# A change to a kernel

A Trainium2 kernel in Tile. Each change is traced through the code before it is run; then its result is given, and at the end why.

## The inputs

From the reference program:

~~~python
D_MODEL = 1024
BATCH = 1
SEQ = 256
DEPTH = 4
GRID_W = 64
CTX_LEN = 256
N_MIXERS = 3
D_FF = 4 * D_MODEL
RMS_EPS = 1e-6
ROPE_BASE = 10000.0
Q_BLOCK = 128
FOURIER_GROUPS = 4
DIFF_HEADS = D_MODEL // 128
DIFF_HEAD_DIM = D_MODEL // (2 * DIFF_HEADS)
DIFF_V_DIM = 2 * DIFF_HEAD_DIM
MLA_HEADS = 16
MLA_NOPE_DIM = 64
MLA_ROPE_DIM = 32
MLA_V_DIM = 64
MLA_Q_RANK = 256
MLA_KV_RANK = 128
MLA_DOWN = MLA_Q_RANK + MLA_KV_RANK + MLA_ROPE_DIM
N_FOURIER = (DEPTH + 2) // 3
N_DIFF = (DEPTH + 1) // 3
N_MLA = DEPTH // 3
DEPTH_2 = 2
N_META = 16
BLOCK = 128
EPS = 1e-6
D_INNER = 2 * D_MODEL
SSD_HEAD_DIM = 64
SSD_HEADS = D_INNER // SSD_HEAD_DIM
SSD_GROUPS = 8
SSD_HEADS_PER_GROUP = SSD_HEADS // SSD_GROUPS
SSD_STATE = 128
CONV_WIDTH = 4
CONV_DIM = D_INNER + 2 * SSD_GROUPS * SSD_STATE
ATTN_HEAD_DIM = 64
ATTN_Q_HEADS = D_MODEL // ATTN_HEAD_DIM
ATTN_KV_HEADS = ATTN_Q_HEADS // 4
ATTN_REP = ATTN_Q_HEADS // ATTN_KV_HEADS
D_ATTN = ATTN_Q_HEADS * ATTN_HEAD_DIM
def setup_inputs(seed=0):
    out = dict(first_inputs(seed))
    for name, value in second_inputs(seed + 1).items():
        if name != "x":
            out[name + "_2"] = value
    return out
def setup_inputs(seed=0):
    import zlib
    import numpy as np
    out = dict(_drawn_inputs(seed))
    spreads = {}
    factors = {'fourier_b': 4.533,
     'diff_lambda_q1': 8.0,
     'diff_subln_g': 4.603,
     'mla_q_norm_g': 8.0,
     'mla_kv_norm_g': 8.0,
     'norm1_g_2': 2.787,
     'b_gate_2': 8.0,
     'conv_b_2': 6.111,
     'd_skip_2': 30.722,
     'ssd_norm_g_2': 4.14,
     'q_norm_g_2': 8.0,
     'k_norm_g_2': 8.0,
     'sinks_2': 8.0}
    for name, (base, spread) in spreads.items():
        noise = np.random.default_rng([zlib.crc32(name.encode()), seed]).standard_normal(out[name].shape)
        drawn = base * np.exp(spread * noise) if base else spread * noise
        out[name] = jnp.asarray(drawn.astype(out[name].dtype))
    for name, factor in factors.items():
        out[name] = (out[name] * factor).astype(out[name].dtype)
    return out
~~~

## The kernel

This version passes the check below. Parts that the changes do not touch are left out, as marked.

~~~python
import math
from contextlib import ExitStack
from types import SimpleNamespace
import numpy as np
import concourse.bass as bass
import concourse.tile as tile
from concourse import mybir
F32 = mybir.dt.float32
F32R = mybir.dt.float32r
I32 = mybir.dt.int32
AF = mybir.ActivationFunctionType
ALU = mybir.AluOpType
AX = mybir.AxisListType
P = 128
# ... lines 15 to 17 left out
NL = 256
# ... lines 19 to 105 left out
def prep(inp):
    f = {k: np.asarray(v) for k, v in inp.items()}
    o = dict(_constants())
    o["xtok"] = np.concatenate([f["x"][0], f["ctx"][0]], axis=0).reshape(4, P, 2, 512).transpose(0, 2, 1, 3)
# ... lines 110 to 130 left out
    wq, wk, wv = np.split(f["diff_w_qkv"][0], 3, axis=1)
    o["diff_w"] = np.concatenate(
        [_units(w, 8, 256)[:, 0] for w in (wk, wv, wq, f["diff_w_o"][0])])
    lam = np.stack([f["diff_lambda_q1"][0], f["diff_lambda_k1"][0],
                    f["diff_lambda_q2"][0], f["diff_lambda_k2"][0]])
    o["lam"] = np.ascontiguousarray(np.broadcast_to(lam.reshape(1, 256), (P, 256)))
    mv = [f["diff_subln_g"][0].reshape(P, 1), _vecT(f["mla_q_norm_g"][0]),
          _vecT(f["mla_kv_norm_g"][0])]
    o["mixv"] = np.ascontiguousarray(np.concatenate(mv, axis=1))
    wd = f["mla_w_down"][0]
    wd = np.concatenate([wd[:, :384]] + [wd[:, 384:416]] * 4, axis=1)
    o["mla_wd"] = _units(wd, 8, 256)[:, 0]
    wq = f["mla_w_uq"][0].reshape(256, 16, 96)
    wq = np.concatenate([wq[:, :, 64:].reshape(256, 512), wq[:, :, :64].reshape(256, 1024)], axis=1)
    o["mla_wuq"] = _units(wq, 2, 768)[:, 0]
    wkv = f["mla_w_ukv"][0].reshape(P, 16, 2, 64).transpose(0, 2, 1, 3).reshape(P, 2048)
    o["mla_wukv"] = np.ascontiguousarray(wkv)
    o["mla_wo"] = _units(f["mla_w_o"][0], 8, 256)[:, 0]
    pm = _rot_perm()
    qcols = np.empty((8, 2, 64), np.int64)
    for t in range(8):
        for h in range(2):
            qh = (2 * (t // 4) + h) * 4 + t % 4
            qcols[t, h] = qh * 64 + np.arange(64)
    arows = qcols.reshape(-1)
    qperm = qcols[:, :, pm].reshape(-1)
    kperm = (np.arange(4)[:, None] * 64 + pm[None, :]).reshape(-1)
    u, v2, dtw, wdn, wad, wo2, up, dn = [], [], [], [], [], [], [], []
    for l in range(DEPTH2):
        w = f["w_in_2"][l]
        z, xbc, dt, q, k, v, gt = np.split(w, [2048, 6144, 6176, 7200, 7456, 7712], axis=1)
        cols = []
        for g in range(8):
            cols += [xbc[:, 256 * g:256 * g + 256], xbc[:, 2048 + 128 * g:2176 + 128 * g],
                     xbc[:, 3072 + 128 * g:3200 + 128 * g], z[:, 256 * g:256 * g + 256]]
        big = np.concatenate(cols + [k[:, kperm], q[:, qperm], v, gt], axis=1)
        u.append(_units(big, 8, 256)[:, 0])
        dtw.append(_units(dt, 8, 32)[0, 0])
        wdn.append(_units(f["w_ssd_down_2"][l], 8, 256))
        wad.append(_units(f["w_attn_down_2"][l][arows], 8, 256)[:, 0])
        wo2.append(_units(f["w_o_2"][l], 8, 256)[:, 0])
        up.append(_units(f["w_mlp_up_2"][l], 8, 256)[:, 0])
        dn.append(_units(f["w_mlp_down_2"][l], 8, 256).swapaxes(0, 1))
        cw = f["conv_w_2"][l].reshape(4, 32, P).transpose(2, 1, 0).reshape(P, 128)
        cb = _vecT(f["conv_b_2"][l])
        dtb = np.broadcast_to(f["dt_bias_2"][l], (P, 32))
        al = np.broadcast_to(f["a_log_2"][l], (P, 32))
        dsk = _vecT(np.repeat(f["d_skip_2"][l], 64))
        sg = _vecT(f["ssd_norm_g_2"][l])
        qg = np.tile(f["q_norm_g_2"][l][pm], 2).reshape(P, 1)
        kg = np.tile(f["k_norm_g_2"][l][pm], 2).reshape(P, 1)
        bg = _vecT(f["b_gate_2"][l])
        sk = np.broadcast_to(f["sinks_2"][l][(qcols[:, :, 0] // 64).reshape(-1)], (P, 16))
        v2.append(np.concatenate([cw, cb, dtb, al, dsk, sg, qg, kg, bg, sk], axis=1))
    o["w_in"] = np.stack(u)
    o["w_dt"] = np.stack(dtw)
    o["w_sd"] = np.stack(wdn)
    o["w_ad"] = np.stack(wad)
    o["w_o2"] = np.stack(wo2)
    o["w_up"] = np.stack(up)
    o["w_dn"] = np.stack(dn)
    o["vec2"] = np.ascontiguousarray(np.stack(v2))
    o["metaT"] = np.ascontiguousarray(
        f["meta_tokens_2"].T.reshape(KT, P, NMETA).transpose(1, 0, 2)).reshape(P, KT * NMETA)
    mm = np.zeros((P, 16), np.float32)
    mm[:16] = o.pop("mmask")
    o["mmask"] = mm
    for name, parts in PACKS.items():
        o[name] = np.concatenate([o.pop(k) for k, _ in parts], axis=1)
    return {k: np.ascontiguousarray(v) for k, v in o.items()}
PACKS = {
    "k0": [("ident", 128), ("cT", 16), ("mod_b", 192), ("mixv", 4), ("gains", 120), ("metaT", 128)],
    "mixc": [("rope_d", 512), ("rope_m", 512), ("lam", 256)],
    "k2": [("tri", 144), ("stri", 128), ("hsel", 32), ("rot", 544), ("amask", 416), ("mmask", 16),
           ("last16", 1), ("rsel", 6), ("odd", 1)],
# ... lines 206 to 216 stand in the diff
V2 = dict(cw=0, cb=128, dtb=160, al=192, dsk=224, sg=240, qg=256, kg=257, bg=258, sk=274)
class Body:
    def __init__(self, ctx, tc, I, out, upto=None, dump=None):
        self.ctx, self.tc, self.nc, self.I, self.out = ctx, tc, tc.nc, I, out
        self.upto, self.dump = upto, dump
        self.n = 0
    def nm(self, s):
        self.n += 1
        return f"{s}_{self.n}"
    def pool(self, name, bufs=1, psum=False, ctx=None):
        kw = dict(space=bass.MemoryType.PSUM) if psum else {}
        return (ctx or self.ctx).enter_context(self.tc.tile_pool(name=name, bufs=bufs, **kw))
    def consts(self, name, pool, eng, late=False):
        parts = PACKS[name]
        t = pool.tile([P, sum(n for _, n in parts)], F32, name=name)
        d = eng.dma_start(t, self.I[name])
        if late:
            self.tc.keep_in_program_order(d)
        res, c = {}, 0
        for k, n in parts:
            res[k] = t[:, c:c + n]
            c += n
        return res
    def mm(self, cols=512):
        return self.ps.tile([P, 512], F32, tag="mm", name=self.nm("mm"))
    def aux(self):
        return self.pa.tile([P, 512], F32, tag="aux", name=self.nm("aux"))
    def sm(self, cols, tag=None):
        if tag:
            return self.sp.tile([P, 24], F32, tag=tag, name=self.nm(tag), bufs=2)[:, :cols]
        t = self.sp.tile([P, 16], F32, tag="sm", name=self.nm("sm"))
        return t[:, :cols]
    def g(self, dt=F32):
        return self.gp.tile([P, self.gcols], dt, tag="g", name=self.nm("g"))
    def raw(self, ap, cols):
        r = self.wr.tile([P, 2048], F32, tag="raw", name=self.nm("raw"))
        self.nc.sync.dma_start(r[:, :cols], ap)
        return r
    def loadw(self, ap, kt, c, by="c"):
        nc = self.nc
        n = kt * c
        r = self.raw(ap, n)[:, :n].rearrange("p (k c) -> p k c", c=c)
        halves = []
        for i in range(2):
            if by == "c":
                v, hk, hc = r[:, :, i * c // 2:(i + 1) * c // 2], kt, c // 2
            else:
                v, hk, hc = r[:, i * kt // 2:(i + 1) * kt // 2, :], kt // 2, c
            hi = self.wh.tile([P, 1024], F32R, tag="whi", name=self.nm("whi"))
            lo = self.wl.tile([P, 1024], F32R, tag="wlo", name=self.nm("wlo"))
            hi = hi[:, :hk * hc].rearrange("p (k c) -> p k c", c=hc)
            lo = lo[:, :hk * hc].rearrange("p (k c) -> p k c", c=hc)
            nc.scalar.copy(hi, v)
            nc.vector.tensor_tensor(out=lo, in0=v, in1=hi.bitcast(F32), op=ALU.subtract)
            halves.append((hi, lo))
        if by == "c":
            def get(part, k, c0, c1):
                i = c0 // (c // 2)
                return halves[i][part][:, k, c0 - i * c // 2:c1 - i * c // 2]
        else:
            def get(part, k, c0, c1):
                i = k // (kt // 2)
                return halves[i][part][:, k - i * kt // 2, c0:c1]
        return get
    def mm3(self, ps, w, c0, c1, xs, first=True, last=True):
        mm = self.nc.tensor.matmul
        n = len(xs)
        for k in range(n):
            mm(ps, w(0, k, c0, c1), xs[k][0], start=first and k == 0, stop=False)
            mm(ps, w(0, k, c0, c1), xs[k][1], start=False, stop=False)
        for k in range(n):
            mm(ps, w(1, k, c0, c1), xs[k][0], start=False, stop=last and k == n - 1)
    def linear(self, aps, xs, n, evac, m0=0):
        for u, ap in enumerate(aps):
            w = self.loadw(ap, 8, 256)
            for j in range(2):
                ps = self.mm()
                self.mm3(ps[:, :n], w, j * P, j * P + P, xs)
                evac(m0 + 2 * u + j, ps)
                yield
    def linear_k(self, aps, xs, n, evac, m0=0):
        mm = self.nc.tensor.matmul
        ns = n if isinstance(n, list) else [n] * 2 * len(aps)
        ws = [self.loadw(ap, 8, 256) for ap in aps]
        pss = [self.mm() for _ in range(2 * len(aps))]
        for k in range(8):
            for i, ps in enumerate(pss):
                w = ws[i // 2]
                c0 = (i % 2) * P
                n = ns[i]
                mm(ps[:, :n], w(0, k, c0, c0 + P), xs[k][0][:, :n], start=k == 0, stop=False)
                mm(ps[:, :n], w(0, k, c0, c0 + P), xs[k][1][:, :n], start=False, stop=False)
                mm(ps[:, :n], w(1, k, c0, c0 + P), xs[k][0][:, :n], start=False, stop=k == 7)
            if k < 7:
                yield
# ... lines 312 to 317 stand in the diff
        a, b, lag, q = self.pp
        due = 0.0
        for it in items:
            q.append((it, a(*it)))
            due += rate
            while due >= 1.0:
                next(fill, 0)
                due -= 1.0
            if len(q) > lag:
                it, r = q.pop(0)
                b(*it, r)
    def pipe_end(self, fill, rate):
        a, b, lag, q = self.pp
        while q:
            for _ in range(int(rate)):
                next(fill, 0)
            it, r = q.pop(0)
            b(*it, r)
    def pair(self, n):
        if 2 * n <= self.gcols:
            t = self.g(F32R)
            return t[:, :n], t[:, n:2 * n]
        return self.g(F32R)[:, :n], self.g(F32R)[:, :n]
    def split(self, src):
        nc = self.nc
        n = src.shape[-1]
        hi, lo = self.pair(n)
        nc.scalar.copy(hi, src)
        nc.vector.tensor_tensor(out=lo, in0=src, in1=hi.bitcast(F32), op=ALU.subtract)
        return hi, lo
    def rstd_of(self, ss, dst, scale, eps=None):
        nc = self.nc
        p, n = dst.shape
        wide = n > 32
        tt, ts, stt = nc.vector.tensor_tensor, nc.vector.tensor_scalar, nc.vector.scalar_tensor_tensor
        v, t = [self.tp.tile([P, 512 if wide else 32], F32, tag=w if wide else u, name=self.nm(u), bufs=2)[:p, :n]
                for u, w in (("rv", "t"), ("rt", "t2"))]
        with self.tc.high_priority(AHEAD):
            vs = v.rearrange("p (b j) -> p b j", j=ss.shape[2]) if len(ss.shape) == 3 else v
            if eps is None:
                ts(out=vs, in0=ss, scalar1=scale, scalar2=EPS, op0=ALU.mult, op1=ALU.add)
            else:
                stt(out=vs, in0=ss, scalar=scale, in1=eps, op0=ALU.mult, op1=ALU.add)
            ts(out=dst.bitcast(I32), in0=v.bitcast(I32), scalar1=-0.5, scalar2=float(0x5F3759DF),
               op0=ALU.mult, op1=ALU.add)
            for _ in range(3):
                tt(out=t, in0=dst, in1=dst, op=ALU.mult)
                stt(out=t, in0=t, scalar=-0.5, in1=v, op0=ALU.mult, op1=ALU.mult)
                stt(out=dst, in0=t, scalar=1.5, in1=dst, op0=ALU.add, op1=ALU.mult)
    def blocks(self, n):
        return (n + P - 1) // P
    def rows(self, cols):
        t = self.rp.tile([P, 32], F32, tag="r", name=self.nm("r"))
        return t[:, :cols]
    def colsum(self, ss, sqs, ones, n):
        for g in range(self.blocks(n)):
            c0 = min(g * P, n - P)
            for i, sq in enumerate(sqs):
                self.nc.tensor.matmul(ss[:, g], sq[:, c0:c0 + P], ones, start=i == 0, stop=i == len(sqs) - 1)
    def rowsum(self, ss, j, nj, sqs, sel, n):
        w = sel[:, 96 - 32 * j:224 - 32 * j]
        for i, sq in enumerate(sqs):
            self.nc.tensor.matmul(ss[:, :n], w, sq[:, :n], start=j == 0 and i == 0,
                                  stop=j == nj - 1 and i == len(sqs) - 1)
    def turn(self, ss, n, wins=None):
        rows = P
        wins = wins or [min(g * P, n - P) for g in range(self.blocks(n))]
        nb = len(wins)
        t = self.tp.tile([P, 272], F32, tag="rs", name=self.nm("rs"), bufs=1)
        self.nc.scalar.copy(t[:rows, :n], ss[:rows, :n])
        pt = self.aux()
        for g, c0 in enumerate(wins):
            self.nc.tensor.transpose(pt[:, rows * g:rows * g + rows], t[:rows, c0:c0 + P], self.ident[:rows, :rows])
        return pt[:, :rows * nb].rearrange("p (b r) -> p b r", r=rows)
    def row_roots(self, ss, n, scale):
# ... lines 393 to 424 left out
    def sumsq(self, xs, n):
        nc = self.nc
        acc = None
        for k, x in enumerate(xs):
# ... lines 429 to 465 left out
    def mod_b(self, uu, sb, dst):
        nc = self.nc
        pt = self.aux()
        for b in range(2):
            nc.tensor.transpose(pt[:, b * P:b * P + P], sb[:, b * P:b * P + P], self.ident)
        c0 = 2 * uu
        t2 = self.sm(4)
        nc.vector.tensor_reduce(
            out=t2.rearrange("p (b j) -> p b j", j=2),
            in_=pt[:, :256].rearrange("p (b g q) -> p b q g", g=4, q=32)[:, :, 0:2, :],
# ... lines 476 to 479 left out
    def mod_units(self, units, dst, where="r"):
        prev = None
        for i, uu in enumerate(units):
# ... lines 483 to 516 left out
    def norm_new(self, asc, mod, shc):
        nb = self.nb = SimpleNamespace(asc=asc, mod=mod, shc=shc, done=set(), bc={})
        nb.acc = self.tp.tile([P, 512], F32, tag="sqa", name=self.nm("sqa"), bufs=2)
        nb.hs = [self.pair(NF) for _ in range(KT)]
# ... lines 521 to 528 left out
    def norm_mod(self, s, k):
# ... lines 530 to 533 left out
        _, c0, c1 = BOTH[s]
# ... lines 535 to 560 left out
    def head(self, aps, evac, ns=(NF,) * 4):
        nb, mm = self.nb, self.nc.tensor.matmul
        ws = [self.loadw(ap, 8, 256) for ap in aps]
        pss = [self.mm() for _ in range(4)]
# ... lines 565 to 618 left out
    def pre_head(self, aps, evac, c0=0):
# ... lines 620 to 623 left out
        pss = [self.mm() for _ in range(4)]
# ... lines 625 to 662 left out
    def final_add(self, m):
        nc = self.nc
        if m == 0:
            self.fin = [self.tp.tile([P, 512], F32, tag="sqa", name=self.nm("sqa"), bufs=2) for _ in range(2)]
        x, xm, g = self.x[m][:, :NL], self.xt[m][:, :L2], self.gains[:, 64 + m:65 + m]
        for i, (v, acc) in enumerate(zip((x, xm), self.fin)):
# ... lines 669 to 677 left out
    def final_rstd(self):
# ... lines 679 to 681 left out
        for c, acc, c0 in [(i, self.fin[0], i * P) for i in range(2)] + [(2 + i, self.fin[1], w) for i, w in enumerate(wins)]:
# ... lines 683 to 743 left out
    def start(self, mod):
# ... lines 745 to 766 left out
        for s in range(2):
# ... lines 768 to 775 left out
            for tt in range(2):
                for h in range(2):
                    x = xk[2 * s + tt, h]
                    hi, lo = self.pair(512)
                    last = nc.scalar.activation(hi, x, AF.Copy, scale=r[:, tt:tt + 1])
# ... lines 781 to 810 left out
        with self.tc.issue_after(last.ins), self.tc.issue_after(mlast.ins):
# ... lines 812 to 839 left out
        for g in range(MIXG):
            for half in range(2):
                pq = [self.mm(), self.mm()]
                for i in range(2):
                    first = True
                    for kk in range(2):
# ... lines 846 to 848 left out
                        for n_, (a, b) in enumerate(((c2[i][0], uh), (c2[i][1], uh), (c2[i][0], ul))):
# ... lines 850 to 869 left out
        self.drain(self.mod_units([8, 9, 10, 11], mod, "rggr"))
# ... lines 871 to 874 left out
        for m, ps in enumerate(pss):
# ... lines 876 to 883 left out
        for _ in range(5):
            next(pend)
        self.nb.asc = self.norm_scale(0, 4, 4, mod)
        for _ in self.tail([I["fourier_w"][0, u] for u in (2, 3)], fs, ev, 4):
            next(pend, 0)
        self.drain(pend)
# ... lines 890 to 980 left out
    def transpose_p(self, p, pts, qi):
# ... lines 982 to 985 left out
        for i, pt in enumerate(pts):
            nc.scalar.copy(pt[:, :, qi * P:qi * P + P],
                           ps[:, 256 * i:256 * i + 256].rearrange("p (j q) -> p j q", q=P))
    def diff(self, mod, nxt):
        nc = self.nc
        I = self.I
        lam_init = 0.8 - 0.6 * math.exp(-0.3 * 1)
        self.mixc = self.consts("mixc", self.mixp, nc.sync, True)
        rope, lamv = self.mixc["rope_d"], self.mixc["lam"]
        cos, sin = rope[:, 0:256], rope[:, 256:512]
        pr = self.mixp.tile([P, 2, 64], F32, name="lampr")
        lv = lamv.rearrange("p (a b e) -> p a b e", a=2, b=2)
        nc.vector.tensor_tensor(out=pr, in0=lv[:, :, 0, :], in1=lv[:, :, 1, :], op=ALU.mult)
        l2 = self.mixp.tile([P, 2], F32, name="l2")
        nc.vector.tensor_reduce(out=l2, in_=pr, axis=AX.X, op=ALU.add)
        nc.scalar.activation(l2, l2, AF.Exp)
        nlam = self.mixp.tile([P, 1], F32, name="nlam")
        nc.vector.tensor_tensor(out=nlam, in0=l2[:, 1:2], in1=l2[:, 0:1], op=ALU.subtract)
        nc.vector.tensor_scalar(out=nlam, in0=nlam, scalar1=lam_init, scalar2=None, op0=ALU.subtract)
        sg = self.mixp.tile([P, 1], F32, name="sg")
        nc.vector.tensor_scalar(out=sg, in0=self.mixv[:, 0:1], scalar1=1 - lam_init, scalar2=None,
                                op0=ALU.mult)
        ks, qs, vs = {}, {}, {}
        def ev_rope(dst):
            def ev(m, ps):
                t = self.g()
                self.rope_tile(ps, t, cos, sin, 0, P, 256, SWAP16)
                nc.scalar.copy(t[:, 256:512], ps[:, 256:512])
                dst[m] = t
            return ev
        def kq(g):
            yield from self.linear([I["diff_w"][g]], hs, 512, ev_rope(ks), m0=2 * g)
            yield from self.linear([I["diff_w"][8 + g]], hs, 512, ev_rope(qs), m0=2 * g)
        def val(g):
            w = self.loadw(I["diff_w"][4 + g], 8, 256, by="k")
            for j2 in range(2):
                vs[g, j2] = self.g()[:, :512].rearrange("p (j e) -> p j e", e=256)
            for j in range(4):
                ps = self.mm()
                sl = slice(j * P, j * P + P)
                for k in range(8):
                    nc.tensor.matmul(ps[:, :256], hs[k][0][:, sl], w(0, k, 0, 256), start=k == 0, stop=False)
                    nc.tensor.matmul(ps[:, :256], hs[k][0][:, sl], w(1, k, 0, 256), start=False, stop=False)
                    nc.tensor.matmul(ps[:, :256], hs[k][1][:, sl], w(0, k, 0, 256), start=False, stop=k == 7)
                nc.scalar.copy(vs[g, j // 2][:, j % 2, :], ps[:, :256])
                yield
        scale = 64.0 ** -0.5
        os_, of, kx = {}, {}, {}
        dac, dss, dr = [self.mixp.tile([P, 32], F32, name=nm_) for nm_ in ("dac", "dss", "dr")]
        def keys(h):
            kx[h] = self.split(ks.pop(h)[:, :512])
        def scores(h, it):
            self.rows_add(RATES[1])
            nq, k0, nk = (1, 0, 512) if it < 2 else (2, 256, 256)
            if h == 0 and it == 0:
                keys(0)
            q = self.split(qs[h][:, it * P:(it + nq) * P])
            if it == 2 and h < 7:
                keys(h + 1)
            s = [self.aux(), self.aux()]
            for c in range(nq):
                for n_, (a, b) in enumerate(((0, 0), (0, 1), (1, 0))):
                    for i in range(2):
                        r = slice(64 * i, 64 * i + 64)
                        nc.tensor.matmul(s[i][:, c * nk:c * nk + nk], q[a][r, c * P:c * P + P],
                                         kx[h][b][r, k0:k0 + nk], start=n_ == 0, stop=n_ == 2)
            mx, nm, ac, r = [self.sm(4)[:, :2 * nq] for _ in range(4)]
            for i in range(2):
                nc.vector.tensor_reduce(out=mx[:, i * nq:i * nq + nq], in_=s[i].rearrange("p (c k) -> p c k", c=nq),
                                        axis=AX.X, op=ALU.max)
            nc.vector.tensor_scalar(out=nm, in0=mx, scalar1=-scale, scalar2=None, op0=ALU.mult)
            es = [self.g() for _ in range(2)]
            c0 = 4 * h + it
            for i in (1, 0):
                for c in range(nq):
                    nc.scalar.activation(es[i][:, c * nk:c * nk + nk], s[i][:, c * nk:c * nk + nk], AF.Exp,
                                         bias=nm[:, i * nq + c:i * nq + c + 1], scale=scale,
                                         accum_out=ac[:, c:c + 1] if i else dac[:, c0 + c:c0 + c + 1])
            nc.vector.reciprocal(r[:, :nq], ac[:, :nq])
            nc.vector.scalar_tensor_tensor(out=r[:, :nq], in0=r[:, :nq], scalar=nlam, in1=dac[:, c0:c0 + nq],
                                           op0=ALU.mult, op1=ALU.mult)
            for c in range(nq):
                sl = slice(c * nk, c * nk + nk)
# ... lines 1069 to 1082 stand in the diff
            nj = 4 // nq
            for j in range(4):
                jk = j if it < 2 else 2 + j % 2
                nc.tensor.matmul(o[:, j // nj * P:j // nj * P + P], pt[:, j * P:j * P + P],
                                 vs[g, jk // 2][:, jk % 2, e0:e0 + P], start=j % nj == 0, stop=j % nj == nj - 1)
            nc.scalar.copy(of[h][:, it * P:(it + nq) * P], o[:, :nq * P])
            sq = self.tp.tile([P, 512], F32, tag="sq", name=self.nm("sq"), bufs=2)
            for c in range(nq):
                nc.scalar.activation(sq[:, c * P:c * P + P], o[:, c * P:c * P + P], AF.Square,
                                     accum_out=dss[:, 4 * h + it + c:4 * h + it + c + 1])
            if it == 2:
                hc = slice(4 * h, 4 * h + 4)
                ep = self.sm(4)
                nc.vector.scalar_tensor_tensor(out=ep, in0=dac[:, hc], scalar=EPS, in1=dac[:, hc],
                                               op0=ALU.mult, op1=ALU.mult)
                self.rstd_of(dss[:, hc], dr[:, hc], 1.0 / P, ep)
                o3 = of[h].rearrange("p (q e) -> p q e", e=P)
                nc.vector.tensor_tensor(out=o3, in0=o3, in1=dr[:, hc].unsqueeze(2).to_broadcast([P, 4, P]), op=ALU.mult)
        def finish(h):
            ps = self.aux()
            o = of.pop(h)
            for j in range(4):
                nc.tensor.transpose(ps[:, j * P:j * P + P], o[:, j * P:j * P + P], self.ident)
            hi, lo = self.pair(512)
            nc.scalar.activation(hi, ps, AF.Copy, scale=sg)
            nc.vector.scalar_tensor_tensor(out=lo, in0=ps, scalar=sg, in1=hi.bitcast(F32), op0=ALU.mult,
                                           op1=ALU.subtract)
            os_[h] = (hi, lo)
        def ev_kq0(m, ps):
            ev_rope(ks if m < 2 else qs)(m % 2, ps)
        def qkv(g):
            yield from kq(g)
            yield from val(g)
        def out(m, ps, streams=BOTH):
            if m == 0:
                self.rows_to(12)
                nxt()
            self.resid(m, ps, streams, mod, 2)
            self.norm_add(m, streams[0][1], streams[-1][2])
        yield from self.head([I["diff_w"][0], I["diff_w"][8]], ev_kq0)
# ... lines 1123 to 1147 stand in the diff
        I = self.I
        rope = self.mixc["rope_m"]
        cos, sin = rope[:, 0:256], rope[:, 256:512]
        down = {}
        def ev(m, ps):
            if m == 3:
                t = self.g()
                self.rope_tile(ps, t, cos, sin, 0, P, 256, SWAP8)
                nc.scalar.copy(t[:, 256:512], ps[:, 256:512])
                down["kr"] = t
            else:
                n = NL if m < 2 else NF
                t = self.g()
                nc.scalar.copy(t[:, :n], ps[:, :n])
                sq = self.g()
                nc.scalar.activation(sq[:, :n], ps[:, :n], AF.Square)
                down[m] = (t, sq)
        yield from self.head([I["mla_wd"][0], I["mla_wd"][1]], ev, (NL, NL, NF, NF))
        def nrm(ms, scale, n):
            bc = self.rstd_bcast([down[m][1][:, :n] for m in ms], n, scale)
            res = []
            for m in ms:
                t = self.tp.tile([P, 512], F32, tag="t", name=self.nm("t"), bufs=2)
                nc.vector.scalar_tensor_tensor(out=t[:, :n], in0=down[m][0][:, :n],
                                               scalar=self.mixv[:, 1 + m:2 + m], in1=bc[:, :n],
                                               op0=ALU.mult, op1=ALU.mult)
                res.append(self.split(t[:, :n]))
            return res
        cqn = nrm([0, 1], 1.0 / 256, NL)
        wq = [self.loadw(I["mla_wuq"][0], 2, 768, by="k")]
        qr = []
        for t in range(4):
            ps = self.mm()
            self.mm3(ps[:, :NL], wq[0], t * P, t * P + P, cqn)
            r = self.g()
            self.rope_tile(ps, r, cos, sin, 0, P, NL, SWAP8)
            qr.append(r)
            yield
        kvn = nrm([2], 1.0 / 128, NF)
        wkv = self.loadw(I["mla_wukv"], 1, 2048)
        vs = {}
        for j in range(4):
            for hf in range(2):
                vs[j, hf] = self.g()
                for q2 in range(2):
                    ps = self.mm()
                    sl = slice(j * P, j * P + P)
                    c0 = 1024 + hf * 512 + q2 * 256
                    for a, b, st, sp in ((kvn[0][0], 0, True, False), (kvn[0][0], 1, False, False),
                                         (kvn[0][1], 0, False, True)):
                        nc.tensor.matmul(ps[:, :256], a[:, sl], wkv(b, 0, c0, c0 + 256), start=st, stop=sp)
                    nc.scalar.copy(vs[j, hf][:, q2 * 256:q2 * 256 + 256], ps[:, :256])
        yield
        scale = 96.0 ** -0.5
        os_ = {}
        qn, kn, pts, obank = {}, {}, {}, {}
        def keys(hp):
            ps = self.mm()
            self.mm3(ps, wkv, hp * P, hp * P + P, kvn)
            for i in range(2):
                t = self.g()
                nc.scalar.copy(t[0:64, :512], ps[64 * i:64 * i + 64, :])
                nc.vector.tensor_copy(t[64:96, :512], down["kr"][64:96, :512])
                kn[2 * hp + i] = t
        def queries(hp):
            ps = self.mm()
            if hp < 2:
                self.mm3(ps[:, :NL], wq[0], 512 + hp * P, 640 + hp * P, cqn)
            else:
                if hp == 2:
                    wq.append(self.loadw(I["mla_wuq"][1], 2, 768, by="k"))
                self.mm3(ps[:, :NL], wq[1], (hp - 2) * P, (hp - 1) * P, cqn)
            t = self.g()
            for i in range(2):
                h = 2 * hp + i
# ... lines 1223 to 1226 left out
        def scores(h, qi):
            self.rows_add(RATES[3])
            s = self.aux()
            nc.tensor.matmul(s, qn[h][:, qi * P:qi * P + P], kn[h][0:96, :512], start=True, stop=True)
            mx = self.sm(1)
            nc.vector.tensor_reduce(out=mx, in_=s, axis=AX.X, op=ALU.max)
            nm = self.sm(1)
            nc.vector.tensor_scalar(out=nm, in0=mx, scalar1=-scale, scalar2=None, op0=ALU.mult)
            p = self.g()
            ac = self.sm(1)
            nc.scalar.activation(p[:, :512], s, AF.Exp, bias=nm, scale=scale, accum_out=ac)
            r = self.sm(1)
            nc.vector.reciprocal(r, ac)
            nc.vector.tensor_scalar(out=p[:, :512], in0=p[:, :512], scalar1=r, scalar2=None, op0=ALU.mult)
            return p
        def values(h, qi, p):
            hp, i = h // 2, h % 2
            if qi == 0:
                pts[h] = [self.g()[:, :512].rearrange("p (j q) -> p j q", q=256) for _ in range(2)]
            self.transpose_p(p, pts[h], qi)
            if i == 1 and qi == 1:
                o = self.aux()
                for j in range(4):
                    for ii in range(2):
                        hf, e0 = (2 * hp + ii) // 8, ((2 * hp + ii) % 8) * 64
                        nc.tensor.matmul(o[64 * ii:64 * ii + 64, 0:256], vs[j, hf][:, e0:e0 + 64],
                                         pts[2 * hp + ii][j // 2][:, j % 2], start=j == 0, stop=j == 3)
                os_[hp] = self.split(o[:, :NL])
# ... lines 1255 to 1269 left out
        for _ in range(LEAD):
            next(pj)
        wo = self.linear_k([I["mla_wo"][0], I["mla_wo"][1]], os_, NL, out)
        for hp in range(8):
            items = [(h, qi) for h in (2 * hp, 2 * hp + 1) for qi in range(2)]
            fill = pj if hp < 7 else wo
            if hp == 0:
                self.pipe_begin(scores, values, 2)
            self.pipe_feed(items, fill, 0.5 if hp < 7 else 1)
            yield
        self.pipe_end(wo, 1)
        self.drain(wo)
        yield from self.linear([I["mla_wo"][u] for u in (2, 3)], [os_[h] for h in range(8)], NL, out, m0=4)
    def run(self, gen, rate, start=0, early=iter(())):
        for i, _ in enumerate(gen):
            if i >= 2:
                next(early, 0)
# ... lines 1287 to 1293 left out
    def rows_to(self, n):
        while self.rows_n < n:
            next(self.rows_gen, 0)
            self.rows_n += 1
    def chain(self, *gens):
        for g_ in gens:
            yield from g_
# ... lines 1301 to 1309 left out
    def drain(self, g):
        for _ in g:
            pass
# ... lines 1313 to 1334 left out
    def first(self):
        nc, I = self.nc, self.I
        with ExitStack() as ctx:
            self.x = [t[:, NMETA:] for t in self.xt]
            self.mixp = self.pool("mixp", ctx=ctx)
            self.gp = self.pool("gp", 41, ctx=ctx)
            self.gcols = 520
            mp = self.pool("modp", ctx=ctx)
# ... lines 1343 to 1356 left out
            self.rows_gen = self.chain(self.mod_rows(1, (2,) * 6, mods[1]),
# ... lines 1358 to 1360 left out
            for l in range(DEPTH):
# ... lines 1362 to 1383 left out
                elif l == 1:
                    self.drain(self.diff(mod, nxt_mlp))
                elif l == 2:
                    self.drain(self.mla(BOTH[:1], mod, nxt_mlp))
                    n, streams = NL, BOTH[:1]
                else:
                    self.drain(self.fourier(mod, nxt_mlp))
# ... lines 1391 to 1404 left out
                self.run(mlp, (RATES[0], RATES[2], RATES[4], 0)[l], START,
# ... lines 1406 to 1410 left out
    def dt_path(self, hs, l, v):
# ... lines 1412 to 1420 left out
        pt = self.aux()
        for j, c0 in enumerate(toks):
            nc.tensor.transpose(pt[:, 32 * j:32 * j + 32], raw[:, c0:c0 + P], self.ident[0:32, 0:32])
        tt, ts, stt = nc.vector.tensor_tensor, nc.vector.tensor_scalar, nc.vector.scalar_tensor_tensor
        y, e, z, z2, q = [self.g()[:, :96] for _ in range(5)]
        bias = v("dtb", 32)
        tt(out=y.rearrange("p (j h) -> p j h", h=32), in0=pt[:, 0:96].rearrange("p (j h) -> p j h", h=32),
# ... lines 1428 to 1482 left out
    def ssd_group(self, g, xs, B, C, zs, us):
# ... lines 1484 to 1487 left out
        o0, nq = self.o0, L2 - self.o0
        tt = nc.vector.tensor_tensor
        xdt = []
        for j, c0 in enumerate((0, 128, 144)):
            pt = self.aux()
            for i in range(2):
                nc.tensor.transpose(pt[:, i * P:i * P + P], xs[i][:, c0:c0 + P], self.ident)
            t = self.xd.tile([P, 256], F32, tag=f"xdt{j}", name=self.nm("xdt"))
            tt(out=t.rearrange("p (h e) -> p h e", e=64), in0=pt[:, :256].rearrange("p (h e) -> p h e", e=64),
# ... lines 1497 to 1569 left out
    def ssd_norm(self, half, us):
# ... lines 1571 to 1573 left out
        nq = L2 - self.o0
        for gg in range(4):
            bc = self.aux()
            b = nc.tensor.matmul(bc[:, :nq], self.rsel[:, gg:gg + 1].to_broadcast([P, P]), r, start=True, stop=True)
            self.tc.keep_in_program_order(b)
# ... lines 1579 to 1584 left out
    def qk_ev(self, v, dst):
# ... lines 1586 to 1588 left out
        def flush():
            for jj, t in enumerate(grp):
# ... lines 1591 to 1636 left out
    def attention(self, qt, kt, vT, qr, os_, fill, rate):
# ... lines 1638 to 1640 left out
        o0, nq = self.o0, L2 - self.o0
        va = {}
        for nm_, c0, cn in (("a", 16, 128), ("b", 144, 128), ("m", 0, 16)):
            pt = self.aux()
            for i in range(2):
                nc.tensor.transpose(pt[:, i * P:i * P + P], vT[i][:, c0:c0 + P], self.ident)
            t = self.vz if nm_ == "m" else self.sc.tile([cn, 256], F32, tag="v" + nm_, name=self.nm("v"))
            nc.scalar.copy(t[0:cn], pt[0:cn, 0:256])
            va[nm_] = t
        if not o0:
# ... lines 1651 to 1679 left out
            pt = self.aux()
            for t in range(16):
                nc.tensor.transpose(pt[0:16, 16 * t:16 * t + 16], s3[:, t], self.ident[0:16, 0:16])
            nc.scalar.copy(self.mz[0:16], pt[0:16, 0:256])
        yield
        def probs(t):
            sms, mx = [], self.sm(4)
            ss = [[self.aux(), self.aux()] for _ in range(2)]
            for b, cn in enumerate((144, 272)):
# ... lines 1689 to 1713 left out
            for i in range(2):
                for b, (c0, cn) in enumerate(((0, 144), (144, 272))):
# ... lines 1716 to 1722 left out
            for i in range(2):
                for b, (c0, cn) in enumerate(((0, 144), (144, 272))):
# ... lines 1725 to 1760 left out
        self.pipe_begin(probs, apply, 1)
        self.pipe_feed([(t,) for t in range(8)], fill, rate)
        self.pipe_end(fill, int(rate))
        yield
    def second(self):
        nc, I = self.nc, self.I
        n = L2
        with ExitStack() as ctx:
            kp = self.pool("k2", ctx=ctx)
# ... lines 1770 to 1797 left out
            self.gp = self.pool("g2", 54, ctx=ctx)
            self.gcols = L2
            self.xd = self.pool("xd", 2, ctx=ctx)
            self.sc = self.pool("sc", 1, ctx=ctx)
            for l in range(DEPTH2):
                self.vec = self.sc.tile([P, 290], F32, tag="vec", name=self.nm("vec"))
                nc.sync.dma_start(self.vec, I["vec2"][l])
                def v(nm_, cnt):
                    return self.vec[:, V2[nm_]:V2[nm_] + cnt]
# ... lines 1807 to 1843 left out
                for u in order[2:4]:
                    xs, nu, c0 = part(u, nb.xp, xq)
                    for _ in self.linear([W[u]], xs, nu, lambda m, ps, c0=c0: ev_g3(m, *self.pre_ev(ps, c0)), m0=2 * u):
                        for _ in range(2):
# ... lines 1848 to 1852 left out
                lg = self.chain(*(self.linear([W[u]], *part(u, hs, hq)[:2], ev_g3, m0=2 * u) for u in order[4:]))
                next(lg)
                dtp = self.dt_path(hs, l, v)
                next(dtp)
                for _ in range(NDT):
                    next(lg)
                self.drain(dtp)
# ... lines 1860 to 1876 left out
                fill = iter(())
                for g in range(8):
                    sg_ = self.ssd_group(g, (grp[g, 0], grp[g, 1]), grp[g, 2], grp[g, 3], (grp[g, 4], grp[g, 5]), us)
                    nl, nf = SCHED[g]
                    for i in range(4):
                        next(sg_, 0)
                        if (g, i) == (4, 2):
                            fill = sd(0, self.ssd_norm(0, us))
                        for _ in range((i + 1) * nl // 4 - i * nl // 4):
                            next(lg, 0)
                        for _ in range((i + 1) * nf // 4 - i * nf // 4):
                            next(fill, 0)
                    self.drain(sg_)
                    yield
                self.drain(fill)
# ... lines 1892 to 1898 left out
                def chain(*gens):
                    for g_ in gens:
                        yield from g_
                fill = chain(sd1, lgt)
                yield from self.attention([qk[2 + i] for i in range(8)], [qk[0], qk[1]], [qk[10], qk[11]],
                                          [qk["r", i] for i in range(2)], os_, fill, 2.7)
                self.drain(fill)
# ... lines 1906 to 1937 left out
    def build(self):
# ... lines 1939 to 1950 left out
        self.drain(self.second())
def kernel(**inputs):
# ... lines 1953 to 1956 left out
    I = {k: nc.dram_tensor(f"in_{k}", list(a.shape), F32, kind="ExternalInput").ap() for k, a in arrays.items()}
    out = nc.dram_tensor("out_0", [KT, P, NL], F32, kind="ExternalOutput").ap()
    with tile.TileContext(nc) as tc:
        with ExitStack() as ctx:
            Body(ctx, tc, I, out).build()
    r = run_bass_kernel_spmd(nc, [{f"in_{k}": a for k, a in arrays.items()}], core_ids=[0])
    y = r.results[0]["out_0"].reshape(D, NL)
    return np.ascontiguousarray(y.T).reshape(1, NL, D)
~~~

## The check

Each version is built for the chip and then run in the instruction-level simulator with its race detector on. The run must end, and the outputs must be finite and agree with the reference within bounds. A version can fail by a data race, a semaphore race, a deadlock, NaN or inf, wrong values, a read of memory that it has not written, or a refusal by the build. The simulator fills memory that was never written with NaN and refuses most reads of bytes that still belong to an earlier tile. Tile gives a tile its slot at its first write; tiles of one tag take their slots in the order in which the code first writes them, while other ready work may be reordered; a deadlock over slots is found when the kernel is built.

## Change 1, to the kernel above

~~~diff
--- before.py
+++ after.py
@@ -206,11 +206,10 @@
 }
 NDT = 5
 AHEAD = 200
-RATES = (0.35, 0.13, 0.6, 0.0, 0.3)
+RATES = (0.35, 0.05, 0.6, 0.0, 0.3)
 START = 12
 LEAD = 2
-DIFF_WO = (0, 1, 1, 1, 1, 0, 3)
-DIFF_FIN = ((0, 1), (2, 3), (4,), (5,), (6,), ())
+DIFF_FIN = ((0,), (1, 2), (3,), (4,), (5,), (6,))
 ORDER = [2, 5, 8, 11, 0, 1, 3, 4, 6, 7, 9, 10] + list(range(12, 24))
 SCHED = ((6, 0), (6, 0), (6, 0), (6, 0), (6, 1), (4, 3), (0, 2), (0, 2))
 BOTH = [(0, 0, NL), (1, NL, NF)]
@@ -312,6 +311,14 @@
         for i, ps in enumerate(pss):
             evac(m0 + i, ps)
         yield
+    def in_order(self):
+        nc, keep = self.nc, self.tc.keep_in_program_order
+        ctx = ExitStack()
+        for nm_ in ("matmul", "transpose"):
+            f = getattr(nc.tensor, nm_)
+            setattr(nc.tensor, nm_, lambda *a, f=f, **k: keep(f(*a, **k)))
+            ctx.callback(delattr, nc.tensor, nm_)
+        return ctx
     def pipe_begin(self, a, b, lag):
         self.pp = (a, b, lag, [])
     def pipe_feed(self, items, fill, rate):
@@ -1069,14 +1076,16 @@
                 nc.vector.scalar_tensor_tensor(out=es[0][:, sl], in0=es[1][:, sl], scalar=r[:, c:c + 1],
                                                in1=es[0][:, sl], op0=ALU.mult, op1=ALU.add)
             return es[0]
-        def values(h, it, p):
-            g, e0 = h // 2, (h % 2) * P
-            nq = 1 if it < 2 else 2
+        def turned(h, it, p):
             ps = self.aux()
             for j in range(4):
                 nc.tensor.transpose(ps[:, j * P:j * P + P], p[:, j * P:j * P + P], self.ident)
             pt = self.g()[:, :512]
             nc.scalar.copy(pt, ps)
+            return pt
+        def values(h, it, pt):
+            g, e0 = h // 2, (h % 2) * P
+            nq = 1 if it < 2 else 2
             if it == 0:
                 of[h] = self.g()[:, :512]
             o = self.aux()
@@ -1123,25 +1132,30 @@
         hs = self.nb.hs
         yield from val(0)
         wo = self.linear_k([I["diff_w"][12], I["diff_w"][13]], os_, 512, out)
-        for g in range(4):
-            items = [(h, it) for h in (2 * g, 2 * g + 1) for it in range(3)]
-            fill = qkv(g + 1) if g < 3 else wo
-            if g == 0:
-                self.pipe_begin(scores, values, 1)
-            if g < 3:
-                self.pipe_feed(items, fill, 4 / 3)
-                self.drain(fill)
-            else:
-                for i, it in enumerate(items):
-                    self.pipe_feed([it], wo, DIFF_WO[i])
-                    for h in DIFF_FIN[i]:
+        items = [(h, it) for h in range(8) for it in range(3)]
+        fill = self.chain(*(qkv(g) for g in (1, 2, 3)))
+        last = None
+        with self.in_order():
+            for i, it in enumerate(items):
+                pt = turned(*last) if last else None
+                p = scores(*it)
+                if last:
+                    values(*last[:2], pt)
+                last = (*it, p)
+                j = i - 18
+                for _ in range((i + 1) * 22 // 18 - i * 22 // 18 if j < 0 else 2 if j == 0 else 0):
+                    next(fill)
+                if j >= 0:
+                    if j > 0:
+                        next(wo)
+                    for h in DIFF_FIN[j]:
                         finish(h)
-            yield
-        self.pipe_end(wo, 0)
-        for _ in range(DIFF_WO[6]):
             next(wo)
-        finish(7)
-        self.drain(wo)
+            values(*last[:2], turned(*last))
+            next(wo)
+            finish(7)
+            self.drain(wo)
+        yield
         yield from self.tail([I["diff_w"][12 + u] for u in (2, 3)], [os_[h] for h in range(8)], out, 4)
     def mla(self, streams, mod, nxt):
         nc = self.nc
~~~

### Trace

1. The diff, hunk by hunk.
 - Constants: `RATES[1]` goes from 0.13 to 0.05, which slows `rows_add` in `scores`. `DIFF_WO` goes away, and `DIFF_FIN` now names heads for j = 0..5.
 - New `in_order`: wraps `nc.tensor.matmul` and `nc.tensor.transpose` so that each instruction goes through `keep_in_program_order`, until the stack closes.
 - `values` splits into `turned` (aux PSUM tile, transposes, copy into a `g` tile) and `values` (aux tile `o`, tiles `vs`, `of`).
 - The driver: 24 items, one fill chain of `qkv(1..3)`, scheduled by `(i + 1) * 22 // 18 - i * 22 // 18` and two more at j = 0. Then `wo` steps and `finish` calls. `pipe_feed` and the per-group `self.drain(fill)` go.

2. `RATES[1]`. It is only a pace. `out` at m == 0 still calls `self.rows_to(12)`, whose loop runs `while self.rows_n < n`, so rows that are late are made up there. The body of `rows_add` is left out, and nothing more is drawn from it.

3. `in_order`. Do the generators pick up the wrapped methods? `linear_k` reads `mm = self.nc.tensor.matmul` at its first `next`, which is inside the `with`. `mm3` reads it at each call, and `val` reads `nc.tensor.matmul` each time. `ctx.callback(delattr, ...)` removes the instance attributes on exit. `with self.in_order()` enters an ExitStack that already holds its callbacks, and they run at exit. Whether the engine object accepts attributes, and what `keep_in_program_order` returns, is not printed. In the printed code inside the block no matmul or transpose result is used. This place stays unproven but shows no fault.

4. `turned` and `values`. At iteration i the order is `turned(*last)`, `scores(*it)`, `values(*last[:2], pt)`. `pt` is written by `nc.scalar.copy(pt, ps)` before `values` reads it. `p` is the exponent tile returned by `scores` one iteration earlier. `of[h]` is set when `it == 0`, before its later items. For `it < 2`, `nq` is 1 and `nj = 4 // nq` is 4, so `o` takes 128 columns. For it == 2, `nq` is 2 and `o` takes 256. These agree with the reads that follow. In one iteration the aux tiles are first written in the order ps, s[0], s[1], o, and each is drained by ScalarE or VectorE work that depends only on earlier items. No cycle shows in the printed lines.

5. How many yields does the chain hold? `linear` on one unit has `for j in range(2)` with a yield at the end of each turn, so two. `kq` runs two such calls, which gives four. `val` has `for j in range(4)` with a yield after its copy, which gives four. `qkv(g)` therefore has 8 yields and the chain has 24. Numbering them: qkv(1) is 1 to 8, qkv(2) is 9 to 16, qkv(3) is 17 to 24. The values part is 5 to 8, 13 to 16 and 21 to 24. The driver calls `next` 22 times by i = 17 and twice at j = 0, so 24 calls, and the 24th stops on the last yield without StopIteration.

6. Are the keys and queries ready? After iteration i, floor(22(i+1)/18) calls are done.
 - `keys(2)` comes in `scores(1, 2)`, i = 5, after 6 calls; ks[2] needs call 1.
 - `scores(2, 0)`, i = 6, after 7 calls; qs[2] needs call 3.
 - `keys(4)` at i = 11, after 13 calls; ks[4] needs call 9.
 - `scores(4, 0)` at i = 12, after 14 calls; qs[4] needs call 11.
 - `keys(6)` at i = 17, after 20 calls; ks[6] needs call 17.
 - `scores(6, 0)` at i = 18, after 22 calls; qs[6] needs call 19.
 All of these close.

7. Are the values ready? `values(2g, 0)` runs at iteration i = 6g + 1, before that iteration's own calls. For it = 0, `jk = j` takes 0, 1, 2 and 3, so all four blocks of `val(g)` are read: `vs[g, jk // 2][:, jk % 2, e0:e0 + P]`.
 - g = 1: i = 7. Calls done after i = 6: 7·22 = 154, 154 // 18 = 8. `val(1)` ends at call 8. It closes exactly.
 - g = 2: i = 13. Calls done after i = 12: 13·22 = 286, 286 // 18 = 15, since 16·18 = 288. `val(2)` needs call 16. One call is missing.
 - g = 3: i = 19. Calls done after i = 18: 22 + 2 = 24. `val(3)` ends at call 24. It closes.

8. Following g = 2. After call 15, `val(2)` stands at its third yield: j = 0, 1 and 2 have run `nc.scalar.copy(vs[g, j // 2][:, j % 2, :], ps[:, :256])`. Block j = 3, `vs[2, 1][:, 1, :]`, has not been written. The dictionary entry does exist, because `for j2 in range(2): vs[g, j2] = ...` ran at call 13, so Python raises no KeyError. The tile has its slot too, because j = 2 wrote its first 256 columns.
 At i = 13 the code runs `turned(4, 0)`, `scores(4, 1)` and then `values(4, 0)`, whose j = 3 matmul takes `vs[2, 1][:, 1, 0:128]`, columns 256 to 383 of that tile, as its moving operand. The write comes at the `next(fill)` after it, since iteration 13 brings the total to 308 // 18 = 17.

9. Could something order that write first? Tile derives dependencies from accesses as the code issues them. The read is issued first, so the later copy becomes a write after a read and waits for the matmul. `keep_in_program_order` also fixes the PE's order: the j = 3 value matmul of item (4, 0) precedes the matmuls of `val(2)` j = 3. The old code ran `self.drain(fill)` before leaving each group, so the next group's `val` was complete; the new driver has no such drain. No printed line writes these columns earlier under this tile. The slot's second half either belongs to a previous `g` tile or was never written. Since the simulator refuses a read of an earlier tile's bytes and holds NaN in fresh ones, the read faults on every schedule.

10. Could the first step have shifted the numbering? The chain's first `next` runs qkv(1) to its first yield after one evacuation, and `chain` adds no yield between generators. `val(0)` is drawn by its own `yield from`, outside the chain. So the count of 15 stands.

11. The rest. `wo` step k needs `os_[k]`. finish(0) runs at j = 0 and step 0 at j = 1; finish(1) and finish(2) at j = 1, step 1 at j = 2; finish(3) at j = 2, step 2 at j = 3; finish(4) at j = 3, step 3 at j = 4; finish(5) at j = 4, step 4 at j = 5; finish(6) at j = 5, then steps 5 and 6. finish(7) precedes step 7 in the drain. `finish(5)` at j = 4 comes after `values(5, 2)` at j = 0, and `finish(6)` at j = 5 after `values(6, 2)` at j = 3. `wo` takes its four `mm` tiles at j = 1, after the chain's last use of `mm` at j = 0. This closes.

12. Weighing. The certain fault is the read of `vs[2, 1][:, 1, 0:128]` by `values(4, 0)`, one `next` before `val(2)` writes it. It does not depend on timing. The patched engine methods are the only other doubt, and no printed line turns it into a failure. The forecast is a read of memory not yet written under its tile.

Verdict before the run: it reads memory that it has not written, or goes out of bounds (chance of passing: 4 in 100).

### Result

The version read memory that it had not written, or went out of bounds.

~~~text
RuntimeError: Attempt to read data for sbuf tensor g_1104_5866 (id: 898) accessed memory that's potentially conflicting with
  - g_1093_5839 (line 249, 
~~~

## Trying a fix

Steps 7 to 9 found this: the refused read of g_1104 is likely `vs[2, 1]`, whose unwritten half still overlaps g_1093. Line 249, before the message is cut, belongs to g_1093 and is the `return` of `g`. Call 16 must precede i = 13; only g = 2 lacks one.

~~~diff
--- before.py
+++ after.py
@@ -1144,5 +1144,5 @@
                 last = (*it, p)
                 j = i - 18
-                for _ in range((i + 1) * 22 // 18 - i * 22 // 18 if j < 0 else 2 if j == 0 else 0):
+                for _ in range(((i + 1) * 22 + 2) // 18 - (i * 22 + 2) // 18 if j < 0 else 2 if j == 0 else 0):
                     next(fill)
                 if j >= 0:
~~~

The total becomes 288 // 18 = 16 after i = 12, so `val(2)` is complete before `values(4, 0)`; after i = 6 it is still 8, and after i = 17 still 22. Otherwise only call 5 moves, from i = 4 to i = 3, and takes one `g` slot earlier, while few heads are held. Call 16 takes no new `g` slot. The remaining risk is a slot deadlock from the moved call 5, found when the kernel is built, or a fault that the refused read hid, such as a late ordering fault. Chance of passing: 85 in 100.

The patched version passed the check.

The pass confirms that call 16, made in iteration 12, closes the fault, and that call 5 one iteration earlier fits the slots; no chip ran it. The patch cures the fault and gives up no part of the change. "Call 16 must precede i = 13" is too strict: it must precede `values(4, 0)`, so a `next(fill)` placed before `values` in iteration 13 would also serve.

## Why change 1 failed

The deciding rule comes from the code and the message: a read issued before its write gets the slot's old bytes, and Tile makes the later copy wait for that read. The base's `self.drain(fill)` after each group protected these lines. A chip would be harmed too: the value matmul would add stale bytes into head 4's first query block (not run).

The trace in hindsight. The forecast was right, and steps 7 and 8 decided it. The other margins hold: 8 calls for g = 1, 24 for g = 3, and keys and queries in time. One reason in step 4 is wrong, without effect on the forecast: `s[0]` and `s[1]` are drained by the maximum and the exponentials of the current item, not by work that depends only on earlier items, and from j = 0 on `finish` takes an aux tile as well.

The result settles the doubt of step 3: the patched version keeps `in_order` unchanged, so the wrapped methods build and run. It also settles step 2's slower `rows_add`, whose body is left out, and the aux and `mm` order of steps 4 and 11, in the simulator only. Step 9's choice between an earlier tile's bytes and fresh memory is settled by the message in favour of the earlier tile.

To carry over. When a drained producer generator is replaced by a paced one, count its yields and, for every consumer, the `next` calls made before that consumer's position in the iteration; a paced schedule that is right for the first group and, through its two extra calls at j = 0, for the last can be one call short in a middle one.
